# A change to a kernel

A Trainium2 kernel in raw Bass. Each change is traced through the code before it is run; then its result is given, and at the end why.

## The inputs

From the reference program:

~~~python
D_MODEL = 1024
BATCH = 1
SEQ = 256
DEPTH = 2
D_FF = 2816
FFN_RES_SCALE = 0.5
RMS_EPS = 1e-6
PLE_DIM = 256
QBLK = 128
A_HEADS = 8
A_KV_HEADS = 2
A_GROUP = A_HEADS // A_KV_HEADS
A_HEAD_DIM = 64
WINDOW = 128
B_HEADS = 8
B_Q_LORA = 256
B_KV_LORA = 128
B_NOPE_DIM = 64
B_ROPE_DIM = 32
B_V_DIM = 64
ROPE_THETA = 10000.0
C_HEADS = 16
C_HEAD_DIM = 64
FORGET_BIAS_CENTER = 3.0
N_EVEN = (DEPTH + 1) // 2
N_ODD = DEPTH // 2
EVEN_IN_SPLITS = (A_HEADS * A_HEAD_DIM, A_KV_HEADS * A_HEAD_DIM, A_KV_HEADS * A_HEAD_DIM, B_Q_LORA, B_KV_LORA, B_ROPE_DIM)
EVEN_IN_DIM = A_HEADS * A_HEAD_DIM + 2 * A_KV_HEADS * A_HEAD_DIM + B_Q_LORA + B_KV_LORA + B_ROPE_DIM
EVEN_MIX_DIM = A_HEADS * A_HEAD_DIM + B_HEADS * B_V_DIM
ODD_MIX_DIM = C_HEADS * C_HEAD_DIM
ODD_IN_DIM = 3 * ODD_MIX_DIM + C_HEADS
DEPTH_2 = 1
N_MEM = 256
EPS = 1e-6
NEG = -1e30
MOBA_HEADS = 8
MOBA_HD = 64
MOBA_WIDTH = MOBA_HEADS * MOBA_HD
MOBA_BLOCK = 256
MOBA_TOPK = 3
Q_CHUNK = 128
GMLP_GROUPS = 8
def setup_inputs(seed=0):
    out = dict(first_inputs(seed))
    for name, value in second_inputs(seed + 1).items():
        if name != "x":
            out[name + "_2"] = value
    return out
def setup_inputs(seed=0):
    import zlib
    import numpy as np
    out = dict(_drawn_inputs(seed))
    spreads = {}
    factors = {'ple_norm': 2.811,
     'ev_sinks': 3.7,
     'ev_cq_norm': 4.412,
     'ev_ckv_norm': 3.123,
     'norm_mix_g_2': 4.866,
     'gmlp_norm_g_2': 8.0,
     'norm_xa_g_2': 8.0,
     'norm_mem_g_2': 8.0,
     'norm_ffn_g_2': 30.88,
     'final_g_2': 31.968}
    for name, (base, spread) in spreads.items():
        noise = np.random.default_rng([zlib.crc32(name.encode()), seed]).standard_normal(out[name].shape)
        drawn = base * np.exp(spread * noise) if base else spread * noise
        out[name] = __import__('jax').numpy.asarray(drawn.astype(out[name].dtype))
    for name, factor in factors.items():
        out[name] = (out[name] * factor).astype(out[name].dtype)
    return out
~~~

## The kernel

This version passes the check below. Parts that the changes do not touch are left out, as marked.

~~~python
from contextlib import ExitStack
import concourse.bass as bass
from concourse import mybir
import numpy as np
F32 = mybir.dt.float32
F32R = mybir.dt.float32r
U32 = mybir.dt.uint32
BF16 = mybir.dt.bfloat16
F16 = mybir.dt.float16
ACT = mybir.ActivationFunctionType
ALU = mybir.AluOpType
AX = mybir.AxisListType.X
P = 128
T, D = 256, 1024
NT, KC = T // P, D // P
BLK, UB = 512, 4
FF, FC = 2816, 256
# ... lines 18 to 23 left out
HEADS_C, DC = 16, 64
# ... lines 25 to 34 left out
LEAD = 2
WARM = 10
EV_WIDTHS = (384, 384, 416)
EV_COLS = (0, 384, 768, 1184)
BLOCK = 32
def units(k, n, width=BLK):
    return -(-(k // P) * -(-n // width) // UB)
# ... lines 42 to 55 left out
N_UNITS = sum(n for _, n in stream_plan())
# ... lines 57 to 92 left out
class Signal:
# ... lines 94 to 99 left out
    def also(self, *name):
        self.value[name] = self.count
# ... lines 102 to 110 left out
def build(nc, a, stop=None):
    with ExitStack() as ctx:
# ... lines 113 to 116 left out
        pe_done, act_done = Signal(sem("pe_done")), Signal(sem("act_done"))
        dve_done, pool_done = Signal(sem("dve_done")), Signal(sem("pool_done"))
# ... lines 119 to 121 left out
        chunk_loaded = [[sem(f"chunk_loaded{u}_{b}") for b in range(UB - 1)] + [unit_loaded[u]] for u in range(3)]
# ... lines 123 to 145 left out
        banks = ctx.enter_context(nc.psum_tensor("banks", [P, 8, BLK], F32))
        bank = [banks[:, b, :] for b in range(8)]
# ... lines 148 to 195 left out
        def load_unit(sp, u):
            if u - RING in plain:
                sp.wait_ge(*pe_done["used", u - RING])
            elif u >= RING:
# ... lines 200 to 203 left out
        def split_hi(act, u):
            if u < N_UNITS and u not in plain:
                act.wait_ge(unit_loaded[u % RING], 16 * (u // RING + 1))
                if u >= RING:
                    act.wait_ge(*pe_done["used", u - RING])
                act.activation(w_hi[:, u % RING, :, :], raw[:, u % RING, :, :], ACT.Copy).then_inc(*act_done.mark("w_hi", u))
        def split_lo(e, u):
            if u < N_UNITS and u not in plain:
                e.wait_ge(*act_done["w_hi", u])
                e.tensor_tensor(w_lo[:, u % RING, :, :], raw[:, u % RING, :, :], f32(w_hi[:, u % RING, :, :]),
                                ALU.subtract).then_inc(*dve_done.mark("w_lo", u))
        def split_lo_part(dve, u, b):
# ... lines 216 to 218 left out
            if b == UB - 1:
                dve_done.also("w_lo", u)
        def load_by_chunks(sp, u, meanwhile=None):
            size = P * UB * BLK
            unit = a["w"][stored[u] * size:(stored[u] + 1) * size].rearrange("(p b n) -> p b n", p=P, b=UB)
            for b in range(UB):
                sp.dma_start(raw[:, u, b, :], unit[:, b, :]).then_inc(chunk_loaded[u][b], 16)
                if b == 1 and meanwhile:
                    meanwhile()
        def split_hi_chunk(act, u, b):
            act.wait_ge(chunk_loaded[u][b], 16)
            act.activation(w_hi[:, u, b, :], raw[:, u, b, :], ACT.Copy).then_inc(*act_done.mark("w_hi", u, b))
            if b == UB - 1:
                act_done.also("w_hi", u)
        def split_lo_chunk(dve, u, b):
# ... lines 234 to 236 left out
            if b == UB - 1:
                dve_done.also("w_lo", u)
# ... lines 239 to 242 left out
        def product(pe, out, s, b, width, hi, lo, start, stop, lo_made=None):
            pe.matmul(out, hi, w_hi[:, s, b, 0:width], start=start, stop=False)
            pe.matmul(out, hi, w_lo[:, s, b, 0:width], start=False, stop=False)
            if lo_made:
                pe.wait_ge(*lo_made)
            return pe.matmul(out, lo, w_hi[:, s, b, 0:width], start=False, stop=stop)
        def transpose_to(pe, out, src):
            return pe.transpose(out, src, ident[0:src.shape[0], 0:src.shape[0]])
# ... lines 251 to 255 left out
        def tensor_lift(pe, key, src, k0, chunks, b):
            for k in range(k0, min(k0 + 2, chunks)):
                for t in range(NT):
                    at = (k - k0) * T + t * P
                    last = transpose_to(pe, bank[b][:, at:at + P], src(t, k))
            last.then_inc(*pe_done.mark("lift", key, k0))
        def scalar_lift(act, key, k0, chunks, b, gain_of, hi):
            act.wait_ge(*pe_done["lift", key, k0])
            for k in range(k0, min(k0 + 2, chunks)):
                act.activation(hi[:, k, :], bank[b][:, (k - k0) * T:(k - k0 + 1) * T], ACT.Copy,
                               scale=gain_of(k) if gain_of else 1.0).then_inc(*act_done.mark("lift_hi", key, k))
                act_done.also("one_hi", key, k)
            act_done.also("lift_hi", key, k0)
        def vector_lift(dve, key, k0, chunks, b, gain_of, hi, lo):
            dve.wait_ge(*act_done["lift_hi", key, k0])
            for k in range(k0, min(k0 + 2, chunks)):
                part = bank[b][:, (k - k0) * T:(k - k0 + 1) * T]
# ... lines 273 to 278 left out
                dve_done.also("one_lo", key, k)
            dve_done.also("lift_lo", key, k0)
# ... lines 281 to 292 left out
        def tensor_first(pe, ks, loaded):
            pe.wait_ge(loaded, 16)
            for k in ks:
# ... lines 296 to 298 left out
        def tensor_first_units(pe):
            for k in range(KC):
# ... lines 301 to 318 left out
                if k == UB - 1:
                    last.then_inc(*pe_done.mark("used", 0))
            pe_done.also("used", 1)
        def scalar_first(act):
            for k in range(KC):
                act.wait_ge(*pe_done["lift", "ffa0", k])
                act.activation(x_hi[:, k, :], first_lift(k), ACT.Copy,
                               scale=gain("ffa0", k)).then_inc(*act_done.mark("lift_hi", "ffa0", k))
# ... lines 327 to 342 left out
        def scalar_squares(act, key, src, width, col):
            for t in range(NT):
                if t:
                    act.wait_ge(*act_done["square", key, t - 1])
                act.activation(junk[:, 0:width], src(t), ACT.Square,
                               accum_out=small[:, col + t:col + t + 1]).then_inc(*act_done.mark("square", key, t))
        def vector_mean(dve, key, width, col):
            dve.wait_ge(*act_done["square", key, 1])
            dve.tensor_scalar(small[:, col + 2:col + 4], small[:, col:col + 2], 1.0 / width, EPS,
# ... lines 352 to 356 left out
        def tensor_normed(pe, key, prev, part, banks=(6, 7, 2, 3)):
# ... lines 358 to 360 left out
        def scalar_normed(act, key, part, name, prev, banks=(6, 7, 2, 3), meanwhile=None):
# ... lines 362 to 369 left out
        def vector_normed(dve, key, part, name, banks=(6, 7, 2, 3)):
# ... lines 371 to 375 left out
        def crossed(i):
            return {1: 2, 2: 1}.get(i, i)
        def x_at(first=0):
            return (lambda k: x_hi[:, first + k, :]), (lambda k: x_lo[:, first + k, :])
        def a_at(first=0):
            return (lambda k: a_hi[:, first + k, :]), (lambda k: a_lo[:, first + k, :])
        def mixed_at():
            return ((lambda k: a_hi[:, k, :] if k < 4 else x_hi[:, k, :]),
                    (lambda k: a_lo[:, k, :] if k < 4 else x_lo[:, k, :]))
        def tensor_plain_unit(pe, u, operand, ks, pair, width, base, name):
            pe.wait_ge(unit_loaded[u % RING], 16 * (u // RING + 1))
            for t in range(NT):
                for k in ks:
                    last = pe.matmul(bank[pair[t]][:, 0:width], operand(k)[:, t * P:(t + 1) * P],
# ... lines 390 to 399 stand in the diff
                    lo_made = ready(k) if ready and t == 0 else None
                    last = product(pe, bank[pair[t]][:, 0:width], s, base + k - ks[0], width, hi(k)[:, t * P:(t + 1) * P],
                                   lo(k)[:, t * P:(t + 1) * P], k == 0, k == chunks - 1, lo_made)
# ... lines 403 to 409 stand in the diff
                for i, k0 in enumerate(range(0, chunks, UB)):
                    u = u0 + (n * chunks + k0) // UB
                    if begun and n == 0:
                        continue
                    if n and k0:
                        hand()
                    take(pe, u)
                    tensor_unit(pe, u, operand, chunks, range(k0, k0 + UB), pair, BLK, ready=ready if n == 0 else None,
                                between=hand if n and chunks == UB else None,
                                name=(stage, n) if k0 + UB == chunks else None)
        def tensor_begun_rest(pe, stage, u, att, t, c):
# ... lines 421 to 425 left out
            if c == UB - 1:
                last.then_inc(*pe_done.mark("block", stage, 0, t))
                if t:
                    pe_done.also("used", u)
        def tensor_begin(pe, u, att, i, by_parts=False):
# ... lines 431 to 436 left out
            elif not i:
# ... lines 438 to 441 left out
            if k == UB - 1:
                last.then_inc(*pe_done.mark("unit", u, t))
            if i == NT * UB - 1:
                pe_done.also("used", u)
        def scalar_to_h(act, u0, chunks, hand, ahead=0):
            last = u0 + 2 * chunks // UB - 1
# ... lines 448 to 451 left out
        def vector_to_h(dve, stage, n, begun=False):
            pair = ((6, 7) if begun else (4, 5), (0, 1))[n]
            for t in range(NT):
                dve.wait_ge(*pe_done["block", stage, n, t])
                cols = h[:, t, n * BLK:(n + 1) * BLK]
                dve.tensor_tensor(cols, bank[pair[t]][:, :], cols, ALU.add).then_inc(*dve_done.mark("h", stage, n, t))
            dve_done.also("h", stage, n)
# ... lines 459 to 462 left out
        def tensor_up_half(pe, key, c, i, u, between=None, ready=None, free=None):
            s = u if u < RING else take(pe, u)
            for t in range(NT):
                if free:
                    free(t)
                if t == 1 and between:
                    between()
                for k in range(UB):
                    kk = i * UB + k
                    lo_made = ready(kk) if ready and t == 0 else None
                    last = product(pe, bank[gu(c)[t]][:, :], s, k, BLK, x_hi[:, kk, t * P:(t + 1) * P],
                                   x_lo[:, kk, t * P:(t + 1) * P], kk == 0, kk == KC - 1, lo_made)
                last.then_inc(*pe_done.mark("unit", u, t))
                if i == 1:
                    pe_done.also("up", key, c, t)
            pe_done.also("used", u)
# ... lines 479 to 490 left out
        turned = view(12896, 2, 2, T)
        def turned_by_tensor(c):
            return c == NFC - 1
        def back_at(c):
            if turned_by_tensor(c):
                return bank[BACK][:, :].rearrange("p (f t) -> p f t", f=2)
            return turned[:, c % 2, :, :]
# ... lines 498 to 506 left out
        def vector_back(dve, key, c, quarters):
            b = c % 2
            for q in quarters:
# ... lines 510 to 512 left out
                src = mid[rows, :, b * FC:(b + 1) * FC].rearrange("p t (f o j) -> p t f o j", f=2, j=BLOCK)
                for o in range(P // BLOCK):
                    dst = turned[o * BLOCK:(o + 1) * BLOCK, b, :, :].rearrange("p f (t o i) -> p t f o i", t=NT, i=BLOCK)
                    last = dve.transpose(dst[:, :, :, q, :], src[:, :, :, o, :])
            last.then_inc(*dve_done.mark("back", key, c))
        def tensor_ffn(pe, n, prev, hand):
            def ready(k):
# ... lines 520 to 522 left out
            else:
                tensor_up_half(pe, n, 0, 0, first[n], lambda: tensor_normed(pe, n, prev, 1), ready)
            if n in CROSSED:
                tensor_up_half(pe, n, 1, 0, first[n] + 1)
                tensor_up_half(pe, n, 0, 1, first[n] + 2, None, ready)
                tensor_up_half(pe, n, 1, 1, first[n] + 3)
            else:
                if n != "ffa0":
                    tensor_up_half(pe, n, 0, 1, first[n] + 1, None, ready)
                tensor_up_half(pe, n, 1, 0, first[n] + 2, None, (lambda k: wait_chunk(pe, 2, k)) if n == "ffa0" else None)
                tensor_up_half(pe, n, 1, 1, first[n] + 3)
            for c in range(2, NFC):
                def free(t, c=c):
                    pe.wait_ge(*dve_done["mid", n, 0 if c == 2 else c - 1, t])
                tensor_up_half(pe, n, c, 0, ffn_up(n, c), free=free)
# ... lines 538 to 541 left out
                pe_done.also("used", ffn_down(n, c - 2))
            tensor_back(pe, n, NFC - 1)
            for half in range(2):
                for c in (NFC - 2, NFC - 1):
# ... lines 546 to 548 left out
                    if half == 1:
                        pe_done.also("used", ffn_down(n, c))
                    if half == 1 and c == NFC - 2:
                        hand()
        def scalar_ffn(act, n, prev, hand):
            def silu(c):
                for t in range(NT):
                    act.wait_ge(*pe_done["up", n, c, t])
                    act.activation(gated[:, 2 * (c % 2) + t, :], bank[gu(c)[t]][:, 0:FC], ACT.Silu,
                                   scale=rstd(t)).then_inc(*act_done.mark("silu", n, c, t))
# ... lines 559 to 625 left out
        def vector_acc_to_h(dve, stage, key, c, scale, half):
            dve.wait_ge(*pe_done["down", key, c, half])
            for t in range(NT):
                cols = h[:, t, half * BLK:(half + 1) * BLK]
                dve.scalar_tensor_tensor(cols, bank[2 * t + half][:, :], scale, cols, ALU.mult,
                                         ALU.add).then_inc(*dve_done.mark("h", stage, half, t))
            dve_done.also("h", stage, half)
        ple_in, ple_gate = view(14848, 2, T), view(15360, NT, D)
        PLE_BANKS, PROJ_BANKS, GATE_BANKS = (6, 7, 1, 3), ((4, 5), (0, 2)), ((6, 7), (1, 3))
        def tensor_ple(pe, l, prev, hand):
# ... lines 636 to 639 left out
            for n in range(2):
                tensor_unit(pe, p0, a_at(2), 2, range(2), PROJ_BANKS[n], BLK, base=2 * n, name=(key, "proj", n))
                if n == 0:
                    tensor_normed(pe, key, prev, 1, PLE_BANKS)
            for n in range(2):
                for i in range(2):
# ... lines 646 to 649 left out
                    tensor_unit(pe, u, x_at(), KC, range(4 * i, 4 * i + 4), GATE_BANKS[n], BLK,
                                ready=(lambda k: begin_lift(pe, key, k)) if n == 0 else None, name=(key, n) if i else None)
        def scalar_ple_start(act, l, prev):
            act.wait_ge(p_loaded, 16 * (l + 1))
            act.wait_ge(*pe_done["used", ffn_down(f"ffb{l}", NFC - 2)])
            act.activation(a_hi[:, 2:4, :], ple_in, ACT.Copy).then_inc(*act_done.mark("ple_a_hi", l))
            scalar_normed(act, f"ple{l}", 0, f"ple{l}", prev, PLE_BANKS)
        def scalar_ple(act, l, prev, hand):
            key, g0, p0 = f"ple{l}", first[f"ple_gate{l}"], first[f"ple_proj{l}"]
            def gate(n):
                for t in range(NT):
                    act.wait_ge(*pe_done["block", key, n, t])
                    act.activation(ple_gate[:, t, n * BLK:(n + 1) * BLK], bank[GATE_BANKS[n][t]][:, :], ACT.Sigmoid,
                                   scale=rstd(t)).then_inc(*act_done.mark("ple_gate", l, n, t))
# ... lines 664 to 677 left out
        def vector_ple(dve, l, hand):
            key, g0, p0 = f"ple{l}", first[f"ple_gate{l}"], first[f"ple_proj{l}"]
            def adds(n):
# ... lines 681 to 689 left out
                dve_done.also("h", key, n)
# ... lines 691 to 703 left out
        def tensor_turn(pe, key, src, rows, i, m, b, free=()):
            for signal, name in free:
                pe.wait_ge(*signal[name])
            for j in range(i, i + m):
                for t in range(NT):
                    at = (j - i) * T + t * P
                    last = transpose_to(pe, bank[b][0:rows, at:at + P], src(t, j))
            last.then_inc(*pe_done.mark("turn", key, i))
        def turned_out(e, by, key, i, places, b, scale):
            e.wait_ge(*pe_done["turn", key, i])
            for r0, r1, c0, c1, place in places:
                if by == 0:
                    last = e.activation(place, bank[b][r0:r1, c0:c1], ACT.Copy, scale=scale)
                else:
                    last = e.tensor_scalar(place, bank[b][r0:r1, c0:c1], scale, None, ALU.mult)
            last.then_inc(*(act_done, dve_done)[by].mark("turned", key, i))
        def whole(dst, i, m, rows=P):
            return [(0, rows, 0, m * T, dst[0:rows, i:i + m, :].rearrange("p a b -> p (a b)"))]
        def halves(dst, i, m, top, bottom):
            out = []
            for j in range(m):
                out.append((0, 64, j * T, (j + 1) * T, dst[0:64, top(i + j), :]))
                out.append((64, P, j * T, (j + 1) * T, dst[64:P, bottom(i + j), :]))
            return out
        def scale_out(e, t, psum, place, col=0):
            if t == 0:
                return e.activation(place, psum, ACT.Copy, scale=rstd(t, col))
# ... lines 731 to 737 left out
        class Attention:
            def __init__(self, key, heads, keys, q, k, v, out, sc, ex, bias=None, sink=None, wide=False, prev=None,
                         diagonal=False, base=0, masks=None, more=None, paired=8):
                self.key, self.heads, self.keys, self.q, self.k, self.v, self.out = key, heads, keys, q, k, v, out
                self.sc, self.ex, self.bias, self.sink, self.wide, self.prev = sc, ex, bias, sink, wide, prev
                self.diagonal, self.base, self.masks, self.paired = diagonal, base, masks, paired
# ... lines 744 to 746 left out
            def col(self, i, s):
                return stat[:, i, 2 * ((s + self.base) % HEADS_C):2 * ((s + self.base) % HEADS_C) + 2]
            def ex_at(self, s):
                return self.ex[:, (s + self.base) % 3, :]
            def soft(self, s):
                nk = len(self.keys(self.steps[s][0])) * P
                src = self.sc[:, s % 2, 0:2 * nk] if self.bias else bank[s % 2][:, 0:2 * nk]
                return src.rearrange("p (a b) -> p a b", a=2)
# ... lines 755 to 759 left out
            def ext_at(self, r):
                return self.ext[(r + self.base) % len(self.ext)]
# ... lines 762 to 773 left out
            def tensor_scores(self, pe, s):
                key = self.key
                n, h0 = self.steps[s]
                nk, k0, b = len(self.keys(n)) * P, self.keys(n)[0] * P, s % 2
                if s >= 2:
                    pe.wait_ge(*(dve_done["biased", key, s - 2] if self.bias else act_done["exp", key, s - 2]))
                elif self.prev:
                    pe.wait_ge(*act_done["exp", self.prev, 6 + s])
                for j in range(2):
                    last = pe.matmul(bank[b][:, j * nk:(j + 1) * nk], self.q(h0 + j, n), self.k(h0 + j)[:, k0:k0 + nk],
# ... lines 784 to 789 left out
            def tensor_weights(self, pe, r):
# ... lines 791 to 794 left out
                elif self.prev:
# ... lines 796 to 800 left out
            def tensor_values(self, pe, r):
                key = self.key
                rn, rh = self.steps[r]
                tiles, b = self.keys(rn), 4 + r % 2
                if r >= 2:
                    pe.wait_ge(*dve_done["o_lo", key, r - 2])
                elif self.prev:
                    pe.wait_ge(*dve_done["o_lo", self.prev, 6 + r])
                pe.wait_ge(*act_done["weights", key, r])
                order = [(j, i) for j in range(2) for i in range(len(tiles))]
                if not self.wide:
                    order.sort(key=lambda place: place[1])
                for j, i in order:
                    out = bank[b][:, j * P:(j + 1) * P] if self.wide else bank[b][j * 64:(j + 1) * 64, 0:P]
                    last = pe.matmul(out, self.v(rh + j, tiles[i]),
                                     self.ext_at(r)[:, (j * len(tiles) + i) * P:(j * len(tiles) + i + 1) * P],
                                     start=i == 0, stop=i == len(tiles) - 1)
# ... lines 818 to 939 left out
        att_b = Attention("B", HEADS_B, up_to, lambda hd, n: qt_b[0:WB, hd, n * P:(n + 1) * P], lambda hd: kt_b[0:WB, hd, :],
                          lambda hd, t: v_b[:, t, hd, :], x_at(4), None, ex_e, prev="A", base=8, more=ext_e,
# ... lines 942 to 945 left out
        PIN_BANKS = ((4, 5), (6, 7), (4, 5))
# ... lines 947 to 961 left out
        def tensor_even(pe, prev, hand):
            e0, uq, ukv, o0 = first["ev_in"], first["uq"], first["ukv"], first["ev_out"]
            for at, n in enumerate((2, 1, 0)):
                pair, width = PIN_BANKS[n], EV_WIDTHS[n]
                for i in range(2):
# ... lines 967 to 977 left out
                    tensor_unit(pe, u, x_at(), KC, range(4 * i, 4 * i + 4), pair, width,
                                ready=(lambda k: begin_lift(pe, "mix0", k)) if n == 2 else None,
                                between=(lambda: tensor_normed(pe, "mix0", prev, 1)) if n == 2 and i == 0 else None,
# ... lines 981 to 988 left out
            pe.wait_ge(*act_done["turned", "qa", 0])
            pe.wait_ge(*dve_done["turned", "qa", 2])
            pe.wait_ge(*act_done["masks"])
            for s in range(N_CHAIN):
# ... lines 993 to 995 left out
                if 8 <= s < 12:
                    pe.wait_ge(*act_done["turned", "qb", 2 * (s - 8)])
                    pe.wait_ge(*dve_done["turned", "kb", 2 * (s - 8)])
                if s in (N_CHAIN - 5, N_CHAIN - 4, N_CHAIN - 3):
                    tensor_begun_rest(pe, "mix0", o0 + 1, "B", 0, s - N_CHAIN + 5)
# ... lines 1001 to 1008 left out
                for j in LATENT_TURNS.get(s, ()):
                    src, name, i, b, _, _ = turn_latent(j)
                    signal = (act_done, dve_done)[j % 2]
                    free = [(signal, ("turned", name, i - 2))] if j >= 2 else [((act_done, dve_done)[j], ("kv", 0))]
                    if j == 0:
                        free += [(dve_done, ("rotated", "q"))]
                    if j == 1:
                        free += [(act_done, ("kv", 0)), (dve_done, ("k_rope",))]
                    tensor_turn(pe, name, src, WB, i, 2, b, free)
                if BEGIN <= s < BEGIN + 8:
                    if s == BEGIN:
                        pe.wait_ge(*act_done["turned", "qb", 6])
                        pe.wait_ge(*dve_done["turned", "kb", 6])
                    tensor_begin(pe, o0, "A", s - BEGIN, by_parts=True)
            tensor_begun_rest(pe, "mix0", o0 + 1, "B", 0, UB - 1)
            for c in range(UB):
                tensor_begun_rest(pe, "mix0", o0 + 1, "B", 1, c)
            tensor_to_h(pe, "mix0", o0, mixed_at(), KC, None, hand, begun=True)
        def exp_soon(act):
            act.activation(small[:, 80:81], gains[:, 0:1], ACT.Exp, scale=0.0)
# ... lines 1029 to 1048 left out
        def scalar_even(act, prev, hand):
            e0, o0 = first["ev_in"], first["ev_out"]
# ... lines 1051 to 1070 left out
            turned_out(act, 0, "ka", 0, whole(kt_a, 0, 1), 2, 1.0)
            out_pin(act, 0, 0)
            split_hi(act, o0)
            act.wait_ge(*pool_done["rstd", "ckv"])
            out_q(act, 0, 0)
            turned_out(act, 0, "qa", 0, turn_qa(0), 0, DA ** -0.5)
            out_q(act, 0, 1)
            for s in range(N_CHAIN):
# ... lines 1079 to 1082 left out
                for j in LATENT_TURNS.get(s, ()):
                    if j % 2 == 0:
                        _, name, i, b, scale, dst = turn_latent(j)
                        turned_out(act, 0, name, i, whole(dst, i, 2, WB), b, scale)
                if s == BEGIN:
                    split_hi(act, o0 + 1)
                if s == N_CHAIN - 3:
                    split_hi(act, o0 + LEAD)
            scalar_to_h(act, o0, KC, hand, ahead=1)
        def vector_even(dve, hand):
            e0, o0 = first["ev_in"], first["ev_out"]
# ... lines 1094 to 1118 left out
            turned_out(dve, 1, "qa", 2, turn_qa(2), 3, DA ** -0.5)
            out_q(dve, 1, 1)
            dve.wait_ge(*dve_done["sinks"])
            for s in range(N_CHAIN):
# ... lines 1123 to 1133 left out
                for b in {7: (0,), 8: (1,), 9: (2, 3)}.get(s, ()):
                    split_lo_part(dve, o0, b)
                for j in LATENT_TURNS.get(s, ()):
                    if j % 2:
                        _, name, i, b, scale, dst = turn_latent(j)
                        turned_out(dve, 1, name, i, whole(dst, i, 2, WB), b, scale)
                if s == BEGIN + 1:
                    split_lo(dve, o0 + 1)
            split_lo(dve, o0 + LEAD)
            vector_project_to_h(dve, "mix0", o0, KC, hand, begun=True, ahead=1)
# ... lines 1144 to 1148 left out
        WC, SC = DC + 2, DC ** -0.5
        q_in, k_in = view(0, NT, HEADS_C, WC), view(2112, NT, HEADS_C, WC)
# ... lines 1151 to 1155 left out
        upto = shaped(const("upto"), NT, T)
        PAIRS_C = ((4, 5), (6, 7), (4, 5), (6, 7), (4, 5), (6, 7))
        def attend_c(half):
            h0 = 8 * half
            return Attention(f"C{half}", 8, up_to, lambda hd, n: qt_c[0:WC, h0 + hd, n * P:(n + 1) * P],
                             lambda hd: kt_c[0:WC, h0 + hd, :], lambda hd, t: values_c[:, t, h0 + hd, :],
                             (a_at(), x_at(4))[half], None, ex_c, prev="C0" if half else None,
                             diagonal=True, base=8 * half, more=view(6272, 2, BLK))
        att_c = [attend_c(0), attend_c(1)]
        def turn_c(half, j):
# ... lines 1166 to 1171 stand in the diff
            pe.wait_ge(*dve_done["c", 1])
            for j in range(8):
                src, name, i, b, _, _ = turn_c(0, j)
                free = [((act_done, dve_done)[j % 2], ("turned", turn_c(0, j - 4)[1], i))] if j >= 4 else ()
                tensor_turn(pe, name, src, WC, i, 2, b, free)
# ... lines 1177 to 1183 stand in the diff
                    pe.wait_ge(*act_done["c", n - 2])
                    pe.wait_ge(*dve_done["c", n - 2])
# ... lines 1186 to 1192 stand in the diff
            pe.wait_ge(*act_done["f_hi"])
            pe.wait_ge(*dve_done["f_lo"])
            for k in range(KC):
                last = pe.matmul(bank[0][0:2 * HEADS_C, 0:T], f_both[:, k, :, :].rearrange("p s h -> p (s h)"), x_hi[:, k, :],
                                 start=k == 0, stop=k == KC - 1)
                if k < KC - 1:
                    pe.matmul(bank[0][0:HEADS_C, 0:T], f_hi[:, k, :], x_lo[:, k, :], start=False, stop=False)
                if k == KC - 2:
                    pe.matmul(bank[0][0:HEADS_C, 0:T], f_hi[:, KC - 1, :], x_lo[:, KC - 1, :], start=False, stop=False)
            last.then_inc(*pe_done.mark("forget", 0))
            unit(3)
# ... lines 1204 to 1208 left out
            unit(4)
# ... lines 1210 to 1215 left out
            unit(5)
            tensor_turn_c(pe)
            for s in range(N_CHAIN):
                if s < 4:
                    pe.wait_ge(*(act_done, dve_done)[s % 2]["turned", "kc0", 2 * s])
                if s == 5:
                    pe.wait_ge(*act_done["c", 4])
                    pe.wait_ge(*dve_done["c", 4])
                if 8 <= s < 12:
                    pe.wait_ge(*act_done["turned", "qc1", 2 * (s - 8)])
                    pe.wait_ge(*dve_done["turned", "kc1", 2 * (s - 8)])
                if s in (N_CHAIN - 5, N_CHAIN - 4, N_CHAIN - 3):
# ... lines 1228 to 1243 stand in the diff
                        pe.wait_ge(*dve_done["turned", "kc1", 6])
                    tensor_begin(pe, first["od_out"], "C0", s - BEGIN - 1)
            tensor_begun_rest(pe, "mix1", first["od_out"] + 1, "C1", 0, UB - 1)
            for c in range(UB):
                tensor_begun_rest(pe, "mix1", first["od_out"] + 1, "C1", 1, c)
            tensor_to_h(pe, "mix1", first["od_out"], mixed_at(), KC, None, hand, begun=True)
        def out_c(e, t, n):
            e.wait_ge(*pe_done["block", "c", n, t])
            kind, h0 = n % 3, n // 3 * 8
            psum = bank[PAIRS_C[n][t]][:, :]
            if kind == 2:
                last = values_out(e, t, psum, values_c[:, t, h0:h0 + 8, :])
            else:
                last = scale_out(e, t, psum.rearrange("p (h d) -> p h d", d=DC), (q_in, k_in)[kind][:, t, h0:h0 + 8, 0:DC])
            last.then_inc(*(act_done, dve_done)[t].mark("c", n))
        def scalar_odd(act, prev, hand):
            o0 = first["od_in"]
            act.wait_ge(wf_loaded, 16)
            act.activation(f_hi[:, :, :], f_raw, ACT.Copy).then_inc(*act_done.mark("f_hi"))
            split_hi(act, o0 + LEAD)
            scalar_normed(act, "mix1", 1, "mix1", prev, MIX1_BANKS)
            act.wait_ge(*pool_done["cleared", "odd"])
            split_hi(act, o0 + 1 + LEAD)
            split_hi(act, o0 + 2 + LEAD)
            out_c(act, 0, 0)
            split_hi(act, o0 + 3 + LEAD)
            act.wait_ge(*dve_done["forget", "below"])
            act.activation(lf, nz, ACT.Exp).then_inc(*act_done.mark("forget", "exp"))
            act.wait_ge(*act_done["forget", "exp"])
            act.activation(lf, lf, ACT.Ln, bias=1.0).then_inc(*act_done.mark("forget", "ln"))
            exp_soon(act)
            out_c(act, 0, 1)
            split_hi(act, o0 + 4 + LEAD)
            split_hi(act, o0 + 5 + LEAD)
            out_c(act, 0, 2)
            for j in range(0, 8, 2):
                _, name, i, b, scale, dst = turn_c(0, j)
                turned_out(act, 0, name, i, whole(dst, i, 2, WC), b, scale)
# ... lines 1282 to 1294 stand in the diff
        def vector_odd(dve, hand):
            o0 = first["od_in"]
            dve.wait_ge(*act_done["f_hi"])
            dve.tensor_tensor(f_lo[:, :, :], f_raw, f32(f_hi[:, :, :]), ALU.subtract).then_inc(*dve_done.mark("f_lo"))
            split_lo(dve, o0 + LEAD)
            vector_normed(dve, "mix1", 1, "mix1", MIX1_BANKS)
            dve.wait_ge(*pool_done["cleared", "odd"])
            split_lo(dve, o0 + 1 + LEAD)
            split_lo(dve, o0 + 2 + LEAD)
            out_c(dve, 1, 0)
            dve.wait_ge(*pe_done["forget", 0])
# ... lines 1306 to 1320 left out
            split_lo(dve, o0 + 3 + LEAD)
            out_c(dve, 1, 1)
            dve.wait_ge(*pe_done["forget", 2])
            sums = shaped(bank[0][:, 0:NT * HEADS_C], NT, HEADS_C, 1)
            dve.tensor_scalar(q_in[:, :, :, DC + 1:], sums, 1.0 / SC, None, ALU.mult).then_inc(*dve_done.mark("forget", "q"))
            dve.tensor_scalar(k_in[:, :, :, DC:DC + 1], sums, -1.0, None, ALU.mult).then_inc(*dve_done.mark("forget", "k"))
            split_lo(dve, o0 + 4 + LEAD)
            split_lo(dve, o0 + 5 + LEAD)
            out_c(dve, 1, 2)
            for j in range(1, 8, 2):
                _, name, i, b, scale, dst = turn_c(0, j)
                turned_out(dve, 1, name, i, whole(dst, i, 2, WC), b, scale)
# ... lines 1333 to 1345 stand in the diff
        def vector_project_to_h(dve, stage, u0, chunks, hand, begun=False, ahead=0):
            per = chunks // UB
            for i in range(ahead, per):
                split_lo(dve, u0 + i + LEAD)
            vector_to_h(dve, stage, 0, begun)
            for i in range(per - 1):
                split_lo(dve, u0 + per + i + LEAD)
            hand()
            vector_to_h(dve, stage, 1)
            split_lo(dve, u0 + 2 * per - 1 + LEAD)
        def pool_odd(pool):
# ... lines 1357 to 1372 left out
        def turn_m(j):
# ... lines 1374 to 1377 left out
            return (lambda t, x: flat_qk[:, t, 512 + x * P:512 + (x + 1) * P]), "km", i, 1.0, whole(kt_m, i, 2)
# ... lines 1379 to 1407 left out
        def tensor_moba(pe, prev, hand):
            m0, mo, gm, kv, o2 = (first[n] for n in ("in2", "moba", "gmlp", "xkv", "out2"))
            def unit(i):
                n, k0, u = i // 2, 4 * (i % 2), m0 + crossed(i)
                take(pe, u)
                if n >= 2 and not k0:
                    pe.wait_ge(*act_done["m", (0, 1, 3, 2, 4, 6, 7)[n - 2]])
                    if n in (2, 3, 5):
                        pe.wait_ge(*dve_done["m", (0, 1, 3, 2)[n - 2]])
                tensor_unit(pe, u, x_at(), KC, range(k0, k0 + 4), PAIRS_M[n], BLK,
                            ready=(lambda k: begin_lift(pe, "mix2", k)) if n == 0 else None,
                            between=(lambda: tensor_moba_lift(pe, prev, 1)) if i == 0 else None, name=("m", n) if k0 else None)
            for i in (0, 2, 1, 3, 4, 5, 6, 7):
                unit(i)
            pe.wait_ge(*dve_done["rotated", "m"])
            for j in range(4):
                src, name, i, _, _ = turn_m(j)
                tensor_turn(pe, name, src, P, i, 2, j)
            unit(8)
            for signal, name in ((act_done, ("turned", "km", 0)), (dve_done, ("turned", "km", 2)), (act_done, ("m", 2)), (dve_done, ("m", 2))):
                pe.wait_ge(*signal[name])
            for s in range(att_m.n_steps - 2):
# ... lines 1430 to 1432 left out
                if s < 9:
                    unit(9 + s)
# ... lines 1435 to 1447 left out
            pe_done.also("used", mo)
            out_part(1, 1)
            pe_done.also("used", mo + 1)
# ... lines 1451 to 1466 left out
            def memory_half(n, u, meanwhile=None):
                for i in range(2):
                    take(pe, u + i)
                    tensor_unit(pe, u + i, x_at(), KC, range(4 * i, 4 * i + 4), ((4, 5), (0, 1))[n], BLK,
                                ready=(lambda k: begin_lift(pe, "mem", k)) if n == 0 else None, name=("mem", n) if i else None)
# ... lines 1472 to 1475 left out
            for n in range(2):
# ... lines 1477 to 1480 left out
                tensor_unit(pe, kv + n, a_at(), 4, range(4), MB_BANKS[n], BLK,
                            ready=(lambda k: begin_lift(pe, "uz", k)) if n == 0 else None, name=("mb", n))
# ... lines 1483 to 1488 left out
            for n in range(2):
                for i in range(2):
# ... lines 1491 to 1496 left out
                    elif i == 0:
                        pe.wait_ge(*act_done["kv_mem", 1])
                        pe.wait_ge(*dve_done["kv_mem", 1])
                    tensor_unit(pe, u, x_at(), KC, range(4 * i, 4 * i + 4), ((4, 5), (0, 1))[n], BLK,
                                ready=(lambda k: begin_lift(pe, "gates", k)) if n == 0 else None,
                                between=(lambda: lift_gates(1)) if n == 0 and i == 0 else None,
                                name=("out2", n) if i else None)
        def out_m(e, t, n):
# ... lines 1505 to 1508 left out
            elif n == 2:
                last = values_out(e, t, psum, values_m[:, t, :, :])
            elif n < 5:
                last = e.activation(uv[:, t, (n - 3) * BLK:(n - 2) * BLK], psum, ACT.Gelu_apprx_tanh, scale=rstd(t))
            else:
                last = e.activation(gates[:, t, (n - 5) * BLK:(n - 4) * BLK], psum, ACT.Sigmoid, scale=rstd(t))
            return last
        def scalar_moba(act, prev, hand):
# ... lines 1517 to 1538 left out
            for j in (0, 2):
                _, name, i, scale, places = turn_m(j)
                turned_out(act, 0, name, i, places, j, scale)
# ... lines 1542 to 1581 left out
        def vector_moba(dve, hand):
# ... lines 1583 to 1611 left out
            for j in (1, 3):
                _, name, i, scale, places = turn_m(j)
                turned_out(dve, 1, name, i, places, j, scale)
# ... lines 1615 to 1704 left out
        def tensor_cross(pe, prev, hand):
            q0, xo = first["xq"], first["xo"]
            def queries(i, t, ks):
                for k in ks:
# ... lines 1709 to 1712 left out
            def out_part(t, ks):
                for k in ks:
# ... lines 1715 to 1719 left out
            pe.wait_ge(*act_done["turned", "kx", 0])
            pe.wait_ge(*dve_done["turned", "kx", 2])
# ... lines 1722 to 1725 left out
            queries(0, 1, range(2, 4)).then_inc(*pe_done.mark("used", q0))
            turn_queries(pe, 0)
            queries(1, 1, range(4, 6))
            pe.wait_ge(*dve_done["turned", "qx", 0])
# ... lines 1730 to 1732 left out
            pe_done.also("used", q0 + 1)
# ... lines 1734 to 1736 left out
            pe.wait_ge(*act_done["turned", "qx", 1])
# ... lines 1738 to 1754 left out
            pe_done.also("used", xo)
            tensor_to_h(pe, "cross", xo, a_at(), UB, None, hand, begun=True)
        def scalar_cross_start(act, prev):
            scalar_normed(act, "xa", 0, "xa", prev, XA_BANKS)
            turned_out(act, 0, "kx", 0, whole(kt_x, 0, 2), 6, 1.0)
        def scalar_cross(act, prev, hand):
# ... lines 1761 to 1771 left out
            act.activation(place, psum, ACT.Copy, scale=DX ** -0.5).then_inc(*act_done.mark("turned", "qx", 1))
# ... lines 1773 to 1783 left out
        def vector_cross_start(dve):
            vector_normed(dve, "xa", 0, "xa", XA_BANKS)
            turned_out(dve, 1, "kx", 2, whole(kt_x, 2, 2), 7, 1.0)
        def vector_cross(dve, hand):
# ... lines 1788 to 1791 left out
            dve.tensor_scalar(place, psum, DX ** -0.5, None, ALU.mult).then_inc(*dve_done.mark("turned", "qx", 0))
# ... lines 1793 to 1864 left out
        def wide_pair(pe, out, s, place, source, k0):
            for k in (k0, k0 + 1):
                b, at = place(k)
                pe.matmul(out[:, :], w_hi[:, s, b, at:at + P], source(k).rearrange("p s t -> p (s t)"), start=k == 0, stop=False)
            for k in (k0, k0 + 1):
# ... lines 1870 to 1872 left out
        def tensor_query_unit(pe, s, prev):
            n, i, u = s // 2, s % 2, q0 + s
            slot = take(pe, u)
            def free(half):
                if (n, half) in QUERY_FREE:
                    pe.wait_ge(*dve_done["q_sum", QUERY_FREE[n, half]])
            if n in (1, 2):
                free(i)
                for f in range(2):
                    for k0 in range(0, KC, 2):
                        last = wide_pair(pe, bank[QUERY_BANKS[n][i] + f], slot, lambda k: (k // 2, k % 2 * 2 * P + f * P),
                                         lambda k: x_both[:, k, :, :], k0)
                last.then_inc(*pe_done.mark("query", n, i))
            else:
                for f in range(4):
                    if s == 0 and f == 2:
                        tensor_normed(pe, "ffn", prev, 1)
                    if i == 0 and f % 2 == 0:
                        free(f // 2)
                    for k0 in range(UB * i, UB * i + UB, 2):
                        if n == 0 and f == 0:
                            wait_lift(pe, "ffn", k0)
                        last = wide_pair(pe, bank[QUERY_BANKS[n][f // 2] + f % 2], slot, lambda k: (k - UB * i, f * P),
                                         lambda k: x_both[:, k, :, :], k0)
                    if i and f % 2:
                        last.then_inc(*pe_done.mark("query", n, f // 2))
                if not i:
                    last.then_inc(*pe_done.mark("used", u))
            pe_done.also("used", u)
# ... lines 1902 to 1925 left out
        def scalar_scores(act, n):
            for t in range(NT):
                act.wait_ge(*pe_done["scores", n, t])
                l0 = t * 16 + PER * n
                act.activation(scores[:, l0:l0 + PER, :], bank[2 + t][:, :].rearrange("p (a b) -> p a b", a=PER),
                               ACT.Copy, scale=rstd(t)).then_inc(*act_done.mark("scores", n, t))
        def vector_eight(dve, key, lists, second):
# ... lines 1933 to 1935 left out
            for src, best, _ in lists:
                dve.max(best[:, cols], src).then_inc(*dve_done.mark("max", key, second))
            dve.wait_ge(*dve_done["max", key, second])
            for src, best, at in lists:
                dve.max_index(at[:, cols], best[:, cols], src).then_inc(*dve_done.mark("found", key, second))
            if not second:
                dve.wait_ge(*dve_done["found", key, second])
                for src, best, _ in lists:
                    dve.match_replace(src, best[:, cols], src, NEG * 1e3).then_inc(*dve_done.mark("replaced", key))
# ... lines 1945 to 2006 left out
        def vector_gather(dve, side, to):
            n = TOPK // 2
            while n:
                dst = buf[to].unsqueeze(2) if n == 1 else match[:, :, 0:n, :]
                dve.wait_ge(*dve_done["match", side])
                dve.tensor_tensor(dst, match[:, :, 0:n, :], match[:, :, n:2 * n, :],
                                  ALU.add).then_inc(*dve_done.mark("match", side))
                n //= 2
            dve_done.also("routed", to)
# ... lines 2016 to 2059 left out
        def scalar_table(act, o):
# ... lines 2061 to 2063 left out
            for i in range(2):
                act.activation(oct_table[:, o % N_STAGES, :, 4 * i:4 * i + 4, :].rearrange("p q t j -> p t q j"),
                               bank[((0, 1), (2, 3))[o % 2][i]][:, :].rearrange("p (t q j) -> p t q j", t=4, q=N_PIECES),
                               ACT.Copy, scale=1.0 / ROUTE_SCALE).then_inc(*act_done.mark("table", o))
# ... lines 2068 to 2084 left out
        def scalar_scaled(act):
            for t in range(NT):
                act.activation(scaled_h[:, t, :], h_tile(t), ACT.Copy, scale=rstd(t)).then_inc(*act_done.mark("scaled_h"))
# ... lines 2088 to 2101 left out
        def tensor_experts(pe, c, half):
# ... lines 2103 to 2113 left out
            for f in range(2):
                out = bank[PAIRS_P[half][f]]
                for k0 in range(0, KC, 2):
                    last = wide_pair(pe, out, s, lambda k: (k // 2, k % 2 * 2 * P + f * P),
                                     lambda k: wide_both[k // EC][:, k % EC, :, :], k0)
            last.then_inc(*pe_done.mark("block", "wide", n, half))
            pe_done.also("used", u)
# ... lines 2121 to 2158 left out
        def scalar_second(act, c):
            if c >= 3:
                act.wait_ge(*pe_done["used", q0 + down_slot(c - 3) + 1])
# ... lines 2162 to 2165 left out
            act_done.also("second_hi", c)
# ... lines 2167 to 2195 left out
        def tensor_second(pe, c, i):
# ... lines 2197 to 2211 left out
            pe_done.also("used", u)
# ... lines 2213 to 2232 left out
        def scalar_peer(act, prev):
            for s in range(N_SLOTS):
# ... lines 2235 to 2254 left out
                if s == 32:
                    act.wait_ge(*pe_done["routed", "expv"])
                    act.activation(routed[:, 2, :], bank[0][:, 0:T], ACT.Copy, scale=ROUTE_SCALE).then_inc(*act_done.mark("routed", "weight"))
# ... lines 2258 to 2333 left out
        def scalar_out(act):
# ... lines 2335 to 2346 left out
            act.activation(h[:, 1, out_cols(0)], last_gained, ACT.Copy,
                           scale=small[:, 33:34]).then_inc(*act_done.mark("out", 1, 0))
        def vector_out(dve):
            dve.wait_ge(*pe_done["down", "peer", N_CHUNKS - 2, 1])
            dve.tensor_tensor(h[:, 1, out_cols(1)], bank[3][:, :], h[:, 1, out_cols(1)],
                              ALU.add).then_inc(*dve_done.mark("h", "peer", "chunks"))
            for t in range(NT):
                for half in range(2):
                    for n, (c0, c1) in enumerate(last_parts(t, half)):
                        dve.wait_ge(*pe_done["last", t, half, n])
                        if t and half:
                            dve.wait_ge(*dve_done["h", "peer", "chunks"])
# ... lines 2359 to 2491 left out
def pack(w, width=BLK):
# ... lines 2493 to 2569 left out
~~~

## The check

Each version is built for the chip and then run in the instruction-level simulator with its race detector on. The run must end, and the outputs must be finite and agree with the reference within bounds. A version can fail by a data race, a semaphore race, a deadlock, NaN or inf, wrong values, a read of memory that it has not written, or a refusal by the build. The simulator fills memory that was never written with NaN and refuses most reads of bytes that still belong to an earlier tile. The race detector takes semaphore waits and drains, with what follows from them, as order. Queue order serves between TensorE's matmuls and transposes, except in the row-tile case below; on another engine it does not order a compute instruction's write after an earlier compute instruction's read, whatever the distance. It also counts as data races, when nothing orders them, two engines on one PSUM bank and 32-partition quadrant, reads included; two matmuls from different row tiles of one tiling mode into one bank and quadrant; and two Pool instructions in which different Q7 cores both read or both write the same 16 partitions, the cores being counted from each operand's start partition. A wait on an engine's compute instruction covers its earlier compute instructions. Most reads of SBUF or PSUM bytes last written under another tensor's name are refused, padding included.

## Change 1, to the kernel above

~~~diff
--- before.py
+++ after.py
@@ -390,10 +390,10 @@
                                      raw[:, u % RING, base + k - ks[0], 0:width], start=k == ks[0], stop=k == ks[-1])
                 last.then_inc(*pe_done.mark("block", *name, t))
             pe_done.also("used", u)
-        def tensor_unit(pe, u, operand, chunks, ks, pair, width, base=0, ready=None, between=None, name=None):
+        def tensor_unit(pe, u, operand, chunks, ks, pair, width, base=0, ready=None, between=None, name=None, tiles=(0, 1)):
             hi, lo = operand
             s = u % RING
-            for t in range(NT):
+            for t in tiles:
                 if t == 1 and between:
                     between()
                 for k in ks:
@@ -403,7 +403,8 @@
                 last.then_inc(*pe_done.mark("unit", u, t))
                 if name:
                     pe_done.also("block", *name, t)
-            pe_done.also("used", u)
+            if tiles[-1] == NT - 1:
+                pe_done.also("used", u)
         def tensor_to_h(pe, stage, u0, operand, chunks, ready, hand, begun=False):
             for n in range(2):
                 pair = ((6, 7) if begun else (4, 5), (0, 1))[n]
@@ -1166,6 +1167,13 @@
             i = 2 * (j % 4)
             src, name, scale, dst = ((q_in, f"qc{half}", SC, qt_c), (k_in, f"kc{half}", 1.0, kt_c))[j // 4]
             return (lambda t, x: src[:, t, 8 * half + x, :]), name, i, j % 4, scale, dst[:, 8 * half:8 * half + 8, :]
+        LATER_TURNS = {4: ((0, 7),), 5: ((4, 7),), 6: ((1, 6),), 7: ((5, 6),), 8: ((2, 6), (6, 7)), 9: ((3, 6), (7, 7))}
+        LATER_SPLITS = {0: 6, 1: 7, 2: 8, 3: 9, 4: 10, 7: 11}
+        def later_turn_free(j):
+            return {0: ((act_done, ("c", 3)), (dve_done, ("c", 3))), 4: ((act_done, ("turned", "qc1", 0)),),
+                    1: ((act_done, ("c", 5)),), 5: ((act_done, ("turned", "qc1", 2)),),
+                    2: ((dve_done, ("turned", "kc1", 2)),), 6: ((dve_done, ("c", 5)),),
+                    3: ((act_done, ("turned", "qc1", 4)),), 7: ((dve_done, ("turned", "kc1", 4)),)}[j]
         def tensor_turn_c(pe):
             pe.wait_ge(*dve_done["forget", "k"])
             pe.wait_ge(*act_done["c", 1])
@@ -1177,7 +1185,7 @@
         MIX1_BANKS = (0, 2, 1, 3)
         def tensor_odd(pe, prev, hand):
             o0 = first["od_in"]
-            def unit(i):
+            def unit(i, tiles=(0, 1)):
                 n, k0, u = i // 2, 4 * (i % 2), o0 + crossed(i)
                 take(pe, u)
                 if n >= 2 and not k0:
@@ -1186,7 +1194,7 @@
                 tensor_unit(pe, u, x_at(), KC, range(k0, k0 + 4), PAIRS_C[n], BLK,
                             ready=(lambda k: begin_lift(pe, "mix1", k)) if n == 0 else None,
                             between=(lambda: tensor_normed(pe, "mix1", prev, 1, MIX1_BANKS)) if i == 0 else None,
-                            name=("c", n) if k0 else None)
+                            name=("c", n) if k0 else None, tiles=tiles)
             unit(0)
             unit(2)
             unit(1)
@@ -1228,16 +1236,13 @@
                     tensor_begun_rest(pe, "mix1", first["od_out"] + 1, "C1", 0, s - N_CHAIN + 5)
                 att_c[1].tensor_step(pe, s - 8)
                 att_c[0].tensor_step(pe, s)
-                if s < 6:
+                for j, b in LATER_TURNS.get(s, ()):
+                    src, name, i, _, _, _ = turn_c(1, j)
+                    tensor_turn(pe, name, src, WC, i, 2, b, later_turn_free(j))
+                if s < 4:
                     unit(6 + s)
-                if 6 <= s < 10:
-                    if s == 6:
-                        pe.wait_ge(*act_done["c", 5])
-                        pe.wait_ge(*dve_done["c", 5])
-                    for j in (s - 6, s - 2):
-                        src, name, i, _, _, _ = turn_c(1, j)
-                        free = [((act_done, dve_done)[j // 4], ("turned", name, i - 2))] if s > 6 else ()
-                        tensor_turn(pe, name, src, WC, i, 2, 6 + j // 4, free)
+                elif s < 8:
+                    unit(10 + s % 2, (s // 2 - 2,))
                 if BEGIN + 1 <= s < BEGIN + 9:
                     if s == BEGIN + 1:
                         pe.wait_ge(*act_done["turned", "qc1", 6])
@@ -1282,13 +1287,14 @@
             for s in range(N_CHAIN):
                 att_c[0].scalar_step(act, s)
                 att_c[1].scalar_step(act, s - 8)
-                if s < 6:
-                    split_hi(act, o0 + 6 + s + LEAD)
-                    if s % 2:
-                        out_c(act, 0, 3 + s // 2)
-                if 6 <= s < 10:
-                    _, name, i, _, scale, dst = turn_c(1, s - 6)
-                    turned_out(act, 0, name, i, whole(dst, i, 2, WC), 6, scale)
+                for j, b in LATER_TURNS.get(s, ()):
+                    if j < 4:
+                        _, name, i, _, scale, dst = turn_c(1, j)
+                        turned_out(act, 0, name, i, whole(dst, i, 2, WC), b, scale)
+                if s in LATER_SPLITS:
+                    split_hi(act, o0 + LATER_SPLITS[s] + LEAD)
+                if s in (1, 3, 5):
+                    out_c(act, 0, 3 + s // 2)
                 if s == N_CHAIN - 3:
                     split_hi(act, first["od_out"] + LEAD)
             scalar_to_h(act, first["od_out"], KC, hand, ahead=1)
@@ -1333,13 +1339,14 @@
             for s in range(N_CHAIN):
                 att_c[1].vector_step(dve, s - 8)
                 att_c[0].vector_step(dve, s)
-                if s < 6:
-                    split_lo(dve, o0 + 6 + s + LEAD)
-                    if s % 2:
-                        out_c(dve, 1, 3 + s // 2)
-                if 6 <= s < 10:
-                    _, name, i, _, scale, dst = turn_c(1, s - 2)
-                    turned_out(dve, 1, name, i, whole(dst, i, 2, WC), 7, scale)
+                for j, b in LATER_TURNS.get(s, ()):
+                    if j >= 4:
+                        _, name, i, _, scale, dst = turn_c(1, j)
+                        turned_out(dve, 1, name, i, whole(dst, i, 2, WC), b, scale)
+                if s in LATER_SPLITS:
+                    split_lo(dve, o0 + LATER_SPLITS[s] + LEAD)
+                if s in (1, 3, 7):
+                    out_c(dve, 1, 3 + s // 2 - (s == 7))
                 if s == N_CHAIN - 2:
                     split_lo(dve, first["od_out"] + LEAD)
             vector_project_to_h(dve, "mix1", first["od_out"], KC, hand, begun=True, ahead=1)
~~~

### Trace

1. The hunks in order.
- `tensor_unit` gains `tiles`. It loops over those tiles, and `("used", u)` is recorded only when `tiles[-1] == NT - 1`.
- New tables `LATER_TURNS`, `LATER_SPLITS` and `later_turn_free` give the step, bank (6 or 7), unit offset and waits.
- `unit(i, tiles)` in `tensor_odd` passes the tiles on.
- The PE loop runs turns in steps 4 to 9, units 6 to 9 in steps 0 to 3, and units 10 and 11 by single tiles in steps 4 to 7. The waits on `("c", 5)` of both engines at step 6 go, as do the `i - 2` waits.
- The scalar and vector loops take the same tables. The vector engine's `out_c` of block 5 moves to step 7.

2. The PE loop by hand, with turns before units in each step.
- s=0..3: units 6, 7 (n=3, banks 6, 7) and 8, 9 (n=4, banks 4, 5).
- s=4: turn j=0 in bank 7, then `unit(10, (0,))` in bank 6.
- s=5: turn j=4 in bank 7, then `unit(11, (0,))` in bank 6.
- s=6: turn j=1 in bank 6, then `unit(10, (1,))` in bank 7.
- s=7: turn j=5 in bank 6, then `unit(11, (1,))` in bank 7.
- s=8: j=2 in bank 6, j=6 in bank 7.
- s=9: j=3 in bank 6, j=7 in bank 7.
All eight turns and four tile-units occur once.

3. Does splitting a block break its accumulation? Tile 0 starts with k=0 in bank 6 at s=4 and ends with k=7 at s=5; the turns between them write bank 7. Tile 1 runs in bank 7 at s=6 and s=7, and the turn between them (j=5) writes bank 6. The Trainium skill says a starting matmul clears bits only in its own bank and quadrants, so both groups keep their sums.

4. Weights: is unit 11 split in time, given `7: 11` in the table? The call is `split_hi(act, o0 + LATER_SPLITS[s] + LEAD)` with LEAD 2. Steps 0 to 4 therefore split units 8 to 12 and step 7 splits unit 13. Unit 11 is split at s=3 and read at s=5. RING's value is left out. If it is 3, unit 13 needs `used` of unit 10, which PE marks at s=6, before ACT's s=7. Unit 12 needs unit 9, used at s=3. No cycle appears, and `used` is recorded only after tile 1.

5. Removed wait on `("c", 5)`: which bytes relied on it? Block 5 is the values half. ACT's part is covered at s=6 by j=1's `(act_done, ("c", 5))`, and DVE's part at s=8 by j=6's `(dve_done, ("c", 5))`. `att_c[1]` begins at s=8, and its values read `values_c` only after its weights exist. The sources of the turns: q heads need `("c", 3)`, waited on both engines by j=0. k heads need `("c", 4)`, waited on both engines by the retained `if s == 5:` before j=4. Those are closed.

6. Consumers. ACT `out_c` runs at s=1, 3, 5 with n=3, 4, 5, and block 5 tile 0 is marked by PE at s=5. DVE runs n=3, 4 at s=1, 3, and at s=7 `3 + 3 - 1` = 5; tile 1 is marked at PE s=7. The keys exist. `turned` at i=0, 2, 4, 6 is produced at s=4/5, 6/7, 8, 9, in time for the waits at s=8 to 11.

7. Bank 6 handovers: block 3 tile 0 to unit 10 tile 0 waits `act_done["c", 3]`. Block 5 tile 0 to j=1 waits ACT's `("c", 5)`. j=1 to j=5 waits ACT's `qc1, 2`; j=5 to j=2 waits DVE's `kc1, 2`; j=2 to j=3 waits ACT's `qc1, 4`. Each new writer waits for the bank's last reader.

8. Bank 7 handovers: block 3 tile 1 to j=0 waits DVE's `("c", 3)`. j=0 to j=4 waits ACT's `qc1, 0`. j=4 to `unit(10, (1,))` is the next one. At s=5 DVE runs `turned_out(dve, 1, "kc1", 0, ..., 7, scale)`, reading bank 7. Which PE wait at s=6 names it or a later DVE mark?

9. Inside `unit`, the guard `n >= 2 and not k0` holds for i=10 (n=5, k0=0). It waits `act_done["c", n - 2]` and `dve_done["c", n - 2]`, that is block 3, copied out at s=1. `take` concerns unit 10's weights, whose DVE half is made at s=2. Neither reaches the DVE read at s=5. The table's `kc1` waits start with j=2, at s=8.

10. Could the turn just before it cover the read? j=1 waits ACT's `("c", 5)`, which follows PE's tile 0 of unit 11. ACT's s=5 list holds no turn, no split and no wait on `("turned", "kc1", 0)`. PE's own completion of turn j=4 orders that write, but says nothing of DVE's read.

11. Could the attention step at s=6 cover it by a later DVE count? Printed `tensor_scores` at step 6 waits `act_done["exp", key, 4]`. Printed `tensor_values` waits `dve_done["o_lo", key, r - 2]` for some earlier r, plus `act_done["weights", key, r]`. The DVE read comes after `vector_step(dve, 5)` in its stream, so only a mark from `vector_step(6)` or later would cover it. The body of `tensor_step` and the waits of `tensor_weights` are left out, so a cover there is not shown. The wait on `("c", 4)` at s=5 suggests that values first run about five steps behind scores, so step 6 would consume results of earlier steps.

12. What the accesses are: PE writes all partitions of bank 7 (tile 1, 512 columns), while DVE reads rows 0 to 65 of bank 7 for `kt_c`. These are different engines on the same bank and quadrants. The Trainium skill says PE write against VectorE read there raises a collision and hardware does not arbitrate; the checker counts it as a data race. If the read were late, keys of head pair 0 in half 1 would also be overwritten by matmul sums.

13. Remaining places: at s=7 `unit(11, (1,))` continues in bank 7 after unit 10. j=6 waits for DVE's copy of block 5, and j=7 for DVE's `kc1, 4`. The writes at `BEGIN + 1` still wait `qc1, 6` and `kc1, 6`. No new operand is illegal: transposes go to PSUM and ACT and DVE read it.

14. Weighing: accumulation, weights, sources and the other handovers close with named lines. One does not: bank 7 from turn j=4 to `unit(10, (1,))`, where the unit's waits date from s=1 and s=2. Only an unseen attention wait could order it. The forecast is a data race on PSUM bank 7.

Verdict before the run: it fails with a data race (chance of passing: 27 in 100).

### Result

The version failed with a data race.

~~~text
PsumBankConflict: PSUM bank conflict (core 0): PE WRITE(banks) and the earlier DVE READ(banks) both use PSUM bank 7, partitions 0-31, and nothing orders them: the earlier instruction is DVE instruction #983 and engine PE is only synchronized with DVE instructions through #982.
Prior Instruction I-15982 : DVE TensorScalarPtr wait:S[pe_done]>=375 out=[dt.float32@arena_set+14464:[[17408, 66], [1, 512]]] in=[dt.float32@banks_set+3584:[[4096, 66], [1, 512]], 1] op0=AluOpType.mult reverse0=False op1=AluOpType.bypass reverse1=False apply_transpose=False is_tensor_scalar_addr=False is_scalar_tensor_tensor=False is_tensor_tensor_scan=False negate_second_output=False  update:S[dve_done]++1
Current Instruction I-4152 :  PE Matmult wait:S[dve_done]>=515 out=[dt.float32@banks_set+3584:[[4096, 128], [1, 512]]] in=[dt.float32r@w_hi_set:[[6144, 128], [1, 512]], dt.float32r@x_both_set+128:[[4096, 128], [1, 128]]] start_tensor_calc=True stop_tensor_calc=False tile_size=(128, 128) tile_position=(0, 0) 
~~~

## Trying a fix

Step 8 found it. DVE #983, waiting pe_done>=375, reads 66 rows of bank 7 at 3584: turn j=4. PE I-4152, tile 1 of unit 10, waits only dve_done>=515; coverage stops at #982. PE needs a wait on ("turned", "kc1", 0) before that tile.

~~~diff
--- before.py
+++ after.py
@@ -1243,4 +1243,6 @@
                     unit(6 + s)
                 elif s < 8:
+                    if s == 6:
+                        pe.wait_ge(*dve_done["turned", "kc1", 0])
                     unit(10 + s % 2, (s // 2 - 2,))
                 if BEGIN + 1 <= s < BEGIN + 9:
~~~

The wait names the DVE read itself, so tile 1 of unit 10 starts only after it; unit 11 follows on PE in the same bank. The read belongs to DVE step 5 and needs turn j=4, which PE issued a step earlier, so no cycle appears. The other handovers in banks 6 and 7 have named waits. The remaining risk is a fault in left-out attention or ring lines that this race hid. Chance of passing: 88 in 100.

The patched version passed the check.

The pass confirms that a wait on DVE's own mark closes the bank 7 handover, and the check found no second fault behind it; the patched version was not run on a chip. The patch cures the fault and keeps every hunk of the change. It gives up only the overlap of DVE's copy-out of turn j=4 with the first matmuls of unit 10's tile 1. No other printed handover in banks 6 and 7 needs mending.

## Why change 1 failed

The rule is the check's: two engines on one bank and quadrant need an order. Before the change, units 10 and 11 came ahead of all later turns, and those waited for `("c", 5)` of both engines at s=6, so no unit followed a turn into bank 7. A chip would be exposed too: the Trainium skill says that such a collision raises an error and mostly corrupts the read.

The trace in hindsight. Steps 8 and 9 decided it, and both hold: the handover that lacked a wait, and the unit's own waits, which are too old.

Step 11 rested on the left-out `tensor_step` body and on a guess that values run "about five steps behind scores". The message settles that doubt: no unseen wait covers the read. Step 4 left RING open; the message's `w_hi` row of 6144 elements, 3 × 4 × 512, fits 3, the value that the step tried. The trace named no second fault, and the patched version passes with one added wait.

To carry over. When a change interleaves two users of one PSUM bank, list the bank's writers in the new order and check that each is ordered after the last copy-out by another engine, by its own wait or by what other waits already cover; a guard written for the earlier order may name an older reader.
